# A change to a kernel

A Trainium2 kernel in raw Bass for eight cores. Each change is traced through the code before it is run; then its result is given, and at the end why.

## The inputs

From the reference program:

~~~python
D_MODEL = 1024
BATCH = 2
SEQ = 8192
DEPTH = 2
N_MIXERS = 2
CONV_WIDTH = 31
POOL_WINDOWS = (2, 4, 8, 16)
N_POOL_GROUPS = len(POOL_WINDOWS)
POOL_GROUP_DIM = D_MODEL // N_POOL_GROUPS
D_FF = ((8 * D_MODEL // 3 + 255) // 256) * 256
N_ADA = 6
EPS = 1e-6
N_CONV_LAYERS = (DEPTH + 1) // 2
N_POOL_LAYERS = DEPTH // 2
def setup_inputs(seed: int = 0) -> dict:
    key = jax.random.key(seed)
    ks = iter(jax.random.split(key, 32))
    D, F = D_MODEL, D_FF
    nrm = lambda shape, s: jax.random.normal(next(ks), shape, jnp.float32) * s
    return {
        "x": nrm((BATCH, SEQ, D), 1.0),
        "c": nrm((BATCH, D), 1.0),
        "ada_w": nrm((DEPTH, D, N_ADA * D), 0.5 * D ** -0.5),
        "ada_b": nrm((DEPTH, N_ADA * D), 0.01),
        "norm_mix_g": 1.0 + nrm((DEPTH, D), 0.02),
        "norm_ffn_g": 1.0 + nrm((DEPTH, D), 0.02),
        "conv_w1": nrm((N_CONV_LAYERS, D, 2 * D), D ** -0.5),
        "conv_b1": nrm((N_CONV_LAYERS, 2 * D), 0.01),
        "conv_wdw": nrm((N_CONV_LAYERS, CONV_WIDTH, D), CONV_WIDTH ** -0.5),
        "conv_bdw": nrm((N_CONV_LAYERS, D), 0.01),
        "conv_ln_g": 1.0 + nrm((N_CONV_LAYERS, D), 0.02),
        "conv_ln_b": nrm((N_CONV_LAYERS, D), 0.01),
        "conv_w2": nrm((N_CONV_LAYERS, D, D), D ** -0.5),
        "conv_b2": nrm((N_CONV_LAYERS, D), 0.01),
        "pool_w": nrm((N_POOL_LAYERS, N_POOL_GROUPS, POOL_GROUP_DIM, POOL_GROUP_DIM), POOL_GROUP_DIM ** -0.5),
        "pool_ls": 1.0 + nrm((N_POOL_LAYERS, D), 0.02),
        "ffn_w_gate": nrm((DEPTH, D, F), D ** -0.5),
        "ffn_w_up": nrm((DEPTH, D, F), D ** -0.5),
        "ffn_w_down": nrm((DEPTH, F, D), F ** -0.5),
        "final_g": 1.0 + nrm((D,), 0.02),
    }
~~~

## The kernel

This version passes the check below. Parts that the changes do not touch are left out, as marked.

~~~python
import numpy as np
import contextlib
import concourse.bass as bass
import concourse.mybir as mybir
from concourse.bass_utils import run_bass_kernel_spmd
F32 = mybir.dt.float32
BF16 = mybir.dt.bfloat16
U8 = mybir.dt.uint8
AF = mybir.ActivationFunctionType
ALU = mybir.AluOpType
DSIZE = {F32: 4, BF16: 2, U8: 1}
D = 1024
NCH = 8
# ... lines 14 to 16 left out
TOK = 2048
PH = 8
HB = 6
NB = HB + TOK // PH
NT = NB * PH
TB0 = [0, 54, 106, 158, 210]
TNB = [54, 52, 52, 52, 52]
NTL = len(TB0)
TILES = list(range(NTL))
SKIP = {"a1": 0, "a3": 4, "f0": 4, "pm": 4, "f1": 6, "fin": 6}
# ... lines 27 to 32 stand in the diff
NMAX = PH * max(TNB)
EPS = 1e-6
ADA_BLK = 512
N_ADA_BLK = 6 * D // ADA_BLK
POOL_W = (2, 4, 8, 16)
QB = [12, 13, 13, 13, 13]
# ... lines 39 to 46 left out
class Ev:
    def __init__(self, sem, keys, step=1):
        self.sem = sem
        self.at = {k: step * (i + 1) for i, k in enumerate(keys)}
def blocks(k, j):
    lo = SKIP[k] if j == 0 else 0
    return TB0[j] + lo, TNB[j] - lo
def ncols(k, j):
    return PH * blocks(k, j)[1]
def spread(groups, steps):
    out, s = [], 0
    for g in range(groups):
        k = -(-(steps - s) // (groups - g))
        out.append(list(range(s, s + k)))
        s += k
    return out
PE_LEN = {"mods": 5, "bw": 5, "st": 8, "pw1": 16, "conv": 3, "pw2": 8, "g": 8, "u": 8, "dn": 4, "q": 3, "mix": 5}
CHAIN_LEN = {"st": 0, "rt": 32, "rc": 8, "sc": 5, "ln": 7, "q": 9, "mix": 8, "sq": 3, "xb": 3, "y": 4, "mods": 6}
def weave(base, *tracks):
    out = []
    for n, (t, lo, hi) in enumerate([(base, 0, 1)] + list(tracks)):
        w = [(PE_LEN if n == 0 else CHAIN_LEN).get(s[0], 0) for s in t]
        total, at = max(1, sum(w)), 0
# ... lines 70 to 73 left out
def sq(k, j):
    return [("sq", k, j, c) for c in range(NCH)]
def norm(k, j):
    return [("st", k, j), ("rt", k, j), ("rc", k, j)] + [("sc", k, j, c) for c in range(NCH)]
def lnorm(j):
    return [("st", "a3", j), ("rt", "a3", j), ("rc", "a3", j)] + [("ln", j, c) for c in range(NCH)]
def with_squares(steps, k, j):
    out = []
    for c, s in enumerate(steps):
        out += [s] + ([("sq", k, j, c - 1)] if c else [])
    return out + [("sq", k, j, NCH - 1)]
def ffn_unit(unit, before, k=None):
# ... lines 86 to 90 left out
    for fi, share in enumerate(spread(PIECES[unit[1]][1], len(dn))):
# ... lines 92 to 94 left out
def first_order():
    out = sq("a1", 0) + [("st", "a1", 0), ("rt", "a1", 0), ("rc", "a1", 0), ("mods", 2), ("mods", 3), ("der", 0, "mix")]
    out += [("sc", "a1", 0, c) for c in range(NCH)]
    for j in TILES:
        steps = [("pw1", oc, j) for oc in range(4)]
        for oc in range(4 if j == 0 else 0):
            steps.insert(2 * oc + 1, ("mask", oc))
        if j == 0:
            nxt = sq("a1", 1) + norm("a1", 1)
            steps = [("mods", 0), ("mods", 1), ("der", 0, "sh"), ("bw", 0)] + steps[:4] + [("bw", 1)] + steps[4:]
            out += steps[:8] + nxt[:9] + steps[8:11] + nxt[9:11] + steps[11:] + nxt[11:]
        elif j + 1 < NTL:
            nxt = sq("a1", j + 1) + norm("a1", j + 1)
            out += nxt[:8] + steps[:1] + nxt[8:11] + steps[1:2] + nxt[11:14] + steps[2:3] + nxt[14:17] + steps[3:] + nxt[17:]
# ... lines 109 to 119 stand in the diff
    for i in range(4, 9):
        after[1 + 4 * (i - 4)] += [("mods", i), ("ada", i + 1)]
    after[5].append(("der", 0, "gm"))
    for i, t in enumerate([("xb", j, c) for j in TILES for c in range(NCH)]):
        after[8 + i // 4].append(t)
# ... lines 125 to 141 stand in the diff
            n = 10 + k // 2
            out += [("mods", n), ("ada", n + 1)] + ([("der", 0, "gf")] if k == 3 else [])
        if k == NTL + 1:
            tracks.append(([("wt", 0, 2)], 0, 1))
        pw2 = with_squares([("pw2", k - 1, do) for do in range(NCH)], "f0", k - 1) if 1 <= k <= NTL else []
# ... lines 147 to 150 left out
        base = weave(u, (pw2, 0.1, 1)) if u else pw2
        out += weave(base, *tracks) if base else [s for t in tracks for s in t[0]]
    units = [(0, p, j) for p in range(2, NP - 2) for j in TILES]
    units += [(0, NP - 2, j) for j in range(3)]
    n = 12
    for unit in units:
        _, p, j = unit
        m = []
        if n < 24:
            m = [("mods", n)] + ([("ada", n + 1)] if n < 23 else [])
            if n == 23:
                m += [("der", 1, w) for w in ("mix", "gm", "ffn", "gf")]
            n += 1
        out += weave(ffn_unit(unit, before), (m, 0.5, 0.5))
        if p == 2 and j in (0, 1):
            out.append(("wt", 0, 3 + j))
        elif p == 3 and j == 0:
            out.append(("wt", 0, NP - 1))
        elif p == NP - 2 and j == 0:
            out.append(("pool",))
        before = unit
    units = [(0, NP - 1, 0), (0, NP - 2, 3), (0, NP - 1, 1), (0, NP - 2, 4)] + [(0, NP - 1, j) for j in (2, 3, 4)]
    units += [(1, 0, j) for j in TILES]
    at = {u[2]: i for i, u in enumerate(units) if u[:2] == (0, NP - 1)}
    for u, unit in enumerate(units):
        steps = ffn_unit(unit, before, "pm" if before[:2] == (0, NP - 1) else None)
        tracks = []
# ... lines 178 to 194 left out
        before = unit
# ... lines 196 to 211 left out
def build_nc():
# ... lines 213 to 215 left out
    adaw_d = nc.dram_tensor("adaw", [2, N_ADA_BLK, 128, NCH * ADA_BLK], F32, kind="ExternalInput").ap()
    w1_d = nc.dram_tensor("w1", [4, 128, NCH * 512], F32, kind="ExternalInput").ap()
    wv_d = nc.dram_tensor("wv", [128, NCH * TAP * PH], F32, kind="ExternalInput").ap()
    w2_d = nc.dram_tensor("w2", [128, NCH * D], F32, kind="ExternalInput").ap()
# ... lines 220 to 225 left out
    with contextlib.ExitStack() as st:
# ... lines 227 to 235 left out
        def view(off, shape, dt):
            n = int(np.prod(shape)) * DSIZE[dt]
            a = sb[:, off:off + n].bitcast(dt)
            if len(shape) == 2:
                a = a.rearrange("p (a b) -> p a b", a=shape[0])
            elif len(shape) == 3:
                a = a.rearrange("p (a b c) -> p a b c", a=shape[0], b=shape[1])
            return a
        def cols(buf, n):
            return buf[:, :n].rearrange("p (s b) -> p s b", s=PH)
        X = view(carve(NCH * NT * 4), [NCH, NT], F32)
        UV_off = carve(NCH * NT * 2)
        UV = view(UV_off, [NCH, PH, NB], BF16)
        PVS = view(carve(NPV * 4), [NPV], F32)
        MOD = view(carve(2 * 48 * 4), [2, 48], F32)
        DER = view(carve(2 * 6 * 8 * 4), [2, 6, 8], F32)
        CACT = view(carve(8 * 2), [8], BF16)
        CSIL = view(carve(8 * 4), [8], F32)
        SHB = view(carve(8 * 2), [8], BF16)
        B1E = view(carve(16 * 4), [16], F32)
        EQ = view(carve(16 * 2), [16], BF16)
        ONESD = view(carve(128 * 2), [128], BF16)
        EPSB = view(carve(4), [1], F32)
        RS = [view(carve(NMAX * 4), [NMAX], F32) for _ in range(2)]
        TB = [view(carve(NMAX * 4), [NMAX], F32) for _ in range(2)]
        SG = [view(carve(NMAX * 4), [NMAX], F32) for _ in range(2)]
# ... lines 262 to 264 left out
        HA = view(HA_off, [NCH, NT], BF16)
        SQF = view(HA_off + SLOT, [NCH, 416], BF16)
        MEAN = view(HA_off + SLOT + SQ_BYTES, [416], F32)
        R_off = carve(2 * SLOT + 320)
        W1_off = [R_off, R_off + NCH * 512 * 2, UV_off + 6 * NT * 2, R_off + NCH * 512 * 2]
        W1 = [view(o, [NCH, 512], BF16) for o in W1_off]
        W2 = view(R_off, [NCH, D], BF16)
        SQA = view(R_off + NCH * D * 2, [NCH, 416], BF16)
        CM_off = R_off + NCH * D * 2
# ... lines 274 to 279 stand in the diff
        ring = []
        for b in slot_off:
            ring.append((view(b, [NCH, NF * 128], BF16),
                         view(b + NCH * NF * 128 * 2, [NCH, NF * 128], BF16),
                         view(b + 2 * NCH * NF * 128 * 2, [NF, D], BF16)))
        P_off = slot_off[0]
        PW = view(P_off, [4, 2, 256], BF16)
        BAND = view(P_off + 4096, [4, BANDC], BF16)
        Q = [view(P_off + 4096 + 3520 + i * D * 2, [D], BF16) for i in range(5)]
        SQP = view(P_off + 4096 + 3520 + 5 * D * 2, [NCH, 416], BF16)
        assert 4 * BANDC * 2 <= 3520 and 4096 + 3520 + 5 * D * 2 + SQ_BYTES <= SLOT
        ADA_off = carve(NCH * ADA_BLK * 2)
        ADA = view(ADA_off, [NCH, ADA_BLK], BF16)
        ADA4 = [view(o, [NCH, ADA_BLK], BF16) for o in (UV_off + 4 * NT * 2, ADA_off, HA_off, HA_off + NCH * ADA_BLK * 2)]
        HM = view(ADA_off, [NCH, 416], BF16)
# ... lines 295 to 300 stand in the diff
        def mod_vec(L, v):
            return MOD[:, L, v * 8:(v + 1) * 8]
        def xv(k, j, c):
            t = X[:, c, PH * TB0[j]:PH * (TB0[j] + TNB[j])].rearrange("p (s b) -> p s b", s=PH)
            return t[:, :, TNB[j] - blocks(k, j)[1]:]
        def uv(k, j, c):
            b0, nb = blocks(k, j)
            return UV[:, c, :, b0:b0 + nb]
        ALL = order()
        def of(*kinds):
            return [s for s in ALL if s[0] in kinds]
        PAIR = of("pw1", "g")
        PAIR_I = {s: i for i, s in enumerate(PAIR)}
        OUT = of("conv", "pw2", "dn", "mix")
        BANKED = [t for s in ALL if s[0] in ("mods", "bw", "st", "q", "conv", "pw2", "dn", "mix")
                  for t in ([s, ("var",) + s[1:]] if s[:2] == ("st", "a3") else [s])]
        BANKED_I = {s: i for i, s in enumerate(BANKED)}
        TBS = [s for s in of("sc", "ln") if s[1] != "a1"]
        TBS_I = {s: i for i, s in enumerate(TBS)}
        STS = of("st")
        UNITS = []
        for s in of("g"):
            if s[1:4] not in UNITS:
                UNITS.append(s[1:4])
        UNIT_I = {u: i for i, u in enumerate(UNITS)}
        RING = [(L, p) for L in (0, 1) for p in range(NP)]
        RING_SLOT = [0, 1, 2, 0, 1, 2, 1, 2, 0, 1, 2, 0]
        def sem(name):
            return st.enter_context(nc.semaphore(name))
        d_pv = sem("d_pv")
        d_x = [sem("d_x%d" % j) for j in TILES]
# ... lines 332 to 337 left out
        d_up = [sem("d_up%d" % i) for i in range(3)]
        d_v = [sem("d_v%d" % i) for i in range(3)]
        d_rg = [[sem("d_r%s%d" % (k, i)) for i in range(3)] for k in "gud"]
        d_y = sem("d_y")
        pe_mod = Ev(sem("pe_mod"), of("mods"))
        pe_bw = Ev(sem("pe_bw"), of("bw"))
        pe_stat = Ev(sem("pe_stat"), STS)
        pe_pw1 = Ev(sem("pe_pw1"), of("pw1"))
        pe_g = Ev(sem("pe_g"), of("g"))
        pe_u = Ev(sem("pe_u"), of("u"))
        pe_out = Ev(sem("pe_out"), OUT)
        pe_q = Ev(sem("pe_q"), of("q"))
        act_csil = Ev(sem("act_csil"), [0])
        act_sq = Ev(sem("act_sq"), of("sq"))
        act_mean = Ev(sem("act_mean"), TILES)
        act_rt = Ev(sem("act_rt"), of("rt"))
        act_tb = Ev(sem("act_tb"), TBS)
        act_sg = Ev(sem("act_sg"), PAIR)
        act_v = Ev(sem("act_v"), of("conv"))
        act_xb = Ev(sem("act_xb"), of("xb"))
        act_q = Ev(sem("act_q"), of("q"))
        dve_const = Ev(sem("dve_const"), range(4))
        dve_mod = Ev(sem("dve_mod"), of("mods"))
        dve_b1 = Ev(sem("dve_b1"), of("bw"))
        dve_h = Ev(sem("dve_h"), [s for s in of("sc") if s[1] == "a1"])
        dve_der = Ev(sem("dve_der"), [(L, w) for _, L, k in of("der") for w in ((k, "gm2") if k == "gm" else (k,))])
        dve_var = Ev(sem("dve_var"), [(j, i) for j in TILES for i in range(2)])
        dve_rs = Ev(sem("dve_rs"), of("rc"))
        dve_cen = Ev(sem("dve_cen"), of("ln"))
# ... lines 367 to 372 stand in the diff
        dve_y = Ev(sem("dve_y"), of("y"))
        def slot_of(L, p):
# ... lines 375 to 382 stand in the diff
            return {"a3": ("ln", j, NCH - 1), "fin": ("y", j, NCH - 1)}.get(k, ("sc", k, j, NCH - 1))
        def b1_col(oc, gate):
            return B1E[:, 4 * (oc // 2) + 2 * gate + oc % 2:][:, :1]
# ... lines 386 to 388 left out
        def bank_of(s):
            return PSB[(0, 1, 6, 7)[BANKED_I[s] % 4]]
        def part(j, i):
# ... lines 392 to 394 left out
        def band_own(j, i, g, lo=0):
            rows = PH * QB[j]
            o = 0 if j else PH * 13 + PH * 12 * (0 if i else 1 + lo)
            return BAND[:rows, g, o:o + rows]
        def band_past(j, i, g):
            o = PH * (13 + 3 * 12) + 16 * (2 if (j, i) == (0, 0) else 1 if j == 0 or (j, i) == (1, 0) else 0)
            return BAND[:part(*past(j, i))[1], g, o:o + 16]
        def past(j, i):
            return (j, i - 1) if i or j == 0 else (j - 1, 3)
# ... lines 404 to 425 stand in the diff
                        e.wait_ge(d_ada4[1], 16)
                    if j in (2, 3):
                        e.wait_ge(d_w1[j - 2], 16)
                    a, b = PH * TB0[j], PH * (TB0[j] + TNB[j])
                    e.dma_start(out=X[:, :, a:b], in_=x_d[:, :, a:b]).then_inc(d_x[j], 16)
                up_load(0)
# ... lines 432 to 438 stand in the diff
                    if j in (0, NTL - 1):
                        for c in range(NCH):
                            e.wait_ge(dve_y.sem, dve_y.at["y", j, c])
                            e.dma_start(out=y_d[:, c, a:a + PH * nb].rearrange("p (s b) -> p s b", s=PH),
                                        in_=xv("fin", j, c)).then_inc(d_y, 16)
                    else:
                        e.wait_ge(dve_y.sem, dve_y.at["y", j, NCH - 1])
                        e.dma_start(out=y_d[:, :, a:a + PH * nb], in_=X[:, :, PH * b0:PH * (b0 + nb)]).then_inc(d_y, 16)
                e.wait_ge(d_y, 16 * (NTL - 2 + 2 * NCH))
            @block.gpsimd
            def _(e):
                def ada(i):
                    L, b = divmod(i, N_ADA_BLK)
                    src = adaw_d[L, b].rearrange("p (k c) -> p k c", k=NCH)
                    if i < 4:
                        e.dma_start(out=ADA4[i], in_=src).then_inc(d_ada4[i], 16)
                        return
                    if i == 4:
                        e.wait_ge(pe_mod.sem, pe_mod.at["mods", 1])
                    else:
                        e.wait_ge(pe_mod.sem, pe_mod.at["mods", i - 1])
                    e.dma_start(out=ADA, in_=src).then_inc(d_ada, 16)
                def w1(b):
                    if b == 3:
                        e.wait_ge(pe_pw1.sem, pe_pw1.at["pw1", 3, NTL - 1])
                    e.dma_start(out=W1[b], in_=w1_d[b].rearrange("p (k c) -> p k c", k=NCH)).then_inc(d_w1[b], 16)
# ... lines 465 to 471 stand in the diff
                def weights(L, p):
                    f0, nf = PIECES[p]
                    r = RING.index((L, p))
                    s = RING_SLOT[r]
                    g, u, d = ring[s]
                    if r == 0:
# ... lines 478 to 485 stand in the diff
                    elif r == 8:
                        e.wait_ge(pe_out.sem, pe_out.at["mix", NTL - 1, NCH - 1])
                        e.wait_ge(pe_stat.sem, pe_stat.at["st", "pm", NTL - 1])
                    else:
                        prev = max(i for i in range(r) if RING_SLOT[i] == s)
                        e.wait_ge(pe_out.sem, pe_out.at[("dn",) + RING[prev] + (NTL - 1, NCH - 1)])
# ... lines 492 to 498 left out
                ada(2)
                ada(3)
                e.wait_ge(d_x[0], 16)
                w1(0)
                ada(0)
                ada(1)
                e.wait_ge(d_x[1], 16)
                w1(1)
                e.wait_ge(d_x[NTL - 1], 16)
                e.dma_start(out=WV, in_=wv_d.rearrange("p (a r) -> p a r", r=PH)).then_inc(d_wv, 16)
                w1(2)
                ada(4)
                w1(3)
                w2(0)
                for s in ALL:
                    if s[0] == "ada":
                        ada(s[1])
                    elif s[0] == "w2":
                        w2(s[1])
                    elif s[0] == "wt":
                        weights(s[1], s[2])
                    elif s[0] == "pool":
                        e.wait_ge(pe_out.sem, pe_out.at["dn", 0, NP - 3, NTL - 1, NCH - 1])
# ... lines 522 to 524 left out
            def _(e):
                def bank_free(s):
                    i = BANKED_I[s]
                    if i >= 4:
# ... lines 529 to 535 left out
                        elif t[0] == "conv":
                            e.wait_ge(act_v.sem, act_v.at[t])
# ... lines 538 to 545 left out
                def pair_free(s):
                    i = PAIR_I[s]
                    if i >= 2:
                        t = PAIR[i - 2]
                        if t[0] == "pw1":
                            e.wait_ge(dve_u.sem, dve_u.at[t])
                        else:
                            e.wait_ge(dve_z.sem, dve_z.at[("u",) + t[1:]])
                def mods(s):
# ... lines 555 to 562 left out
                    for jj in range(4):
                        for kc in range(NCH):
                            m = e.matmul(bank_of(s)[:, jj:jj + 1], w[:, kc, jj * 128:(jj + 1) * 128],
                                         CACT[:, kc:kc + 1], start=kc == 0, stop=kc == NCH - 1)
                    m.then_inc(pe_mod.sem, 1)
                def shift_bias(s):
# ... lines 569 to 572 left out
                    for jj in range(4):
                        for kc in range(NCH):
                            m = e.matmul(bank_of(s)[:, jj:jj + 1], W1[b][:, kc, jj * 128:(jj + 1) * 128], SHB[:, kc:kc + 1],
                                         start=kc == 0, stop=kc == NCH - 1)
                    m.then_inc(pe_bw.sem, 1)
                def stat(s):
# ... lines 579 to 583 left out
                    if k == "a3":
                        bank_free(("var", k, j))
                        for c in range(NCH):
                            e.wait_ge(act_sq.sem, act_sq.at["sq", k, j, c])
                            e.matmul(cols(bank_of(s), n), ONESD, uv(k, j, c), start=c == 0, stop=c == NCH - 1)
# ... lines 589 to 595 stand in the diff
                    n = ncols("a1", j)
                    a = PH * TB0[j]
                    w = W1[oc // 2]
                    jj = oc % 2
                    if j == 0:
                        e.wait_ge(d_w1[oc // 2], 16)
                    pair_free(s)
                    pa, pg = pair_banks(s)
                    for kc in range(NCH):
                        if oc == 0:
                            e.wait_ge(dve_h.sem, dve_h.at["sc", "a1", j, kc])
                        e.matmul(pa[:, :n], w[:, kc, jj * 128:(jj + 1) * 128], HA[:, kc, a:a + n],
                                 start=kc == 0, stop=kc == NCH - 1)
                    for kc in range(NCH):
                        m = e.matmul(pg[:, :n], w[:, kc, 256 + jj * 128:256 + (jj + 1) * 128], HA[:, kc, a:a + n],
# ... lines 611 to 625 stand in the diff
                    n = ncols("f0", j)
                    if j == 0 and do == 0:
                        e.wait_ge(d_w2[0], 16)
                        e.wait_ge(d_w2[1], 16)
                    bank_free(s)
                    for kc in range(NCH):
                        if do == 0:
                            e.wait_ge(act_tb.sem, act_tb.at["ln", j, kc])
                        m = e.matmul(cols(bank_of(s), n), W2[:, kc, do * 128:(do + 1) * 128], uv("f0", j, kc),
                                     start=kc == 0, stop=kc == NCH - 1)
                    m.then_inc(pe_out.sem, 1)
                def gate(s):
# ... lines 638 to 643 left out
                    for kc in range(NCH):
                        if p == 0 and fi == 0:
                            e.wait_ge(act_tb.sem, act_tb.at["sc", k, j, kc])
                        m = e.matmul(cols(pair_banks(s)[0], n), ring[slot_of(L, p)][0][:, kc, fi * 128:(fi + 1) * 128],
                                     uv(k, j, kc), start=kc == 0, stop=kc == NCH - 1)
                    m.then_inc(pe_g.sem, 1)
                def up(s):
# ... lines 651 to 655 left out
                    for kc in range(NCH):
                        m = e.matmul(cols(pair_banks(s)[1], n), ring[slot_of(L, p)][1][:, kc, fi * 128:(fi + 1) * 128],
                                     uv(k, j, kc), start=kc == 0, stop=kc == NCH - 1)
                    m.then_inc(pe_u.sem, 1)
                def down(s):
# ... lines 661 to 672 left out
                    m.then_inc(pe_out.sem, 1)
# ... lines 674 to 686 left out
                def mix(s):
# ... lines 688 to 691 left out
                    bank = cols(bank_of(s), n)
                    for i in range(4):
                        if co % 4 == 0:
                            e.wait_ge(act_q.sem, act_q.at["q", j, i, co // 4])
                        b0 = i * QB[j]
                        _, rows, own = part(j, i)
                        twice = j == 0 and i == 0
                        for lo in range(2 if twice else 1):
                            e.matmul(bank[:, :, b0:b0 + QB[j]], own[:rows, co * 128:(co + 1) * 128],
                                     band_own(j, i, g, lo).rearrange("p (s b) -> p s b", s=PH), start=lo == 0, stop=False)
                        _, rows, old = part(*past(j, i))
                        m = e.matmul(bank[:, :, b0:b0 + 2], old[:rows, co * 128:(co + 1) * 128],
                                     band_past(j, i, g).rearrange("p (s b) -> p s b", s=PH), start=False, stop=True)
                    m.then_inc(pe_out.sem, 1)
                for s in ALL:
                    if s[0] == "mods":
                        mods(s)
# ... lines 709 to 712 left out
                    elif s[0] == "pw1":
                        pw1(s)
                    elif s[0] == "conv":
                        conv(s)
# ... lines 717 to 728 left out
            @block.scalar
            def _(e):
                def square(s):
# ... lines 732 to 751 stand in the diff
                        e.wait_ge(dve_x.sem, dve_x.at["dn", 0, NP - 1, j, c])
                    if k == "f1":
                        e.wait_ge(dve_x.sem, dve_x.at["mix", j, c])
# ... lines 755 to 761 stand in the diff
                    rs = rs_buf(k)
                    same = [t for t in of("rt") if rs_buf(t[1]) is rs]
                    i = same.index(s)
                    e.wait_ge(pe_stat.sem, pe_stat.at["st", k, j])
                    if i:
                        t = last_use(*same[i - 1][1:])
# ... lines 768 to 773 left out
                    if k == "a3":
                        e.copy(MEAN[:, :n], bank_of(("st", k, j))[:, :n]).then_inc(act_mean.sem, 1)
                        e.wait_ge(dve_var.sem, dve_var.at[j, 1])
                        e.activation(rs[:, :n], rs[:, :n], AF.Sqrt, bias=EPSB[:, 0:1]).then_inc(act_rt.sem, 1)
                    else:
                        e.activation(rs[:, :n], bank_of(("st", k, j))[:, :n], AF.Sqrt, bias=EPSB[:, 0:1]).then_inc(act_rt.sem, 1)
                def normed(s):
                    _, k, j, c = s
                    n = ncols(k, j)
                    L = 1 if k in ("pm", "f1") else 0
# ... lines 784 to 787 left out
                    src = cols(TB[TBS_I[s] % 2], n)
                    dst = uv(k, j, c)
                    if k == "pm":
# ... lines 791 to 793 left out
                        if j == 0:
                            a = PH * 2
                            e.activation(cols(HM[:, c], a), src[:, :, 0:2], AF.Identity, bias=sh[:, c:c + 1],
                                         scale=gm[:, c:c + 1])
                            src = src[:, :, 2:]
                        src = src.rearrange("p s (i b) -> p s i b", i=4)
                        dst = HM[:, c, a:a + 4 * PH * QB[j]].rearrange("p (i s b) -> p s i b", i=4, s=PH)
                    e.activation(dst, src, AF.Identity, bias=sh[:, c:c + 1], scale=gm[:, c:c + 1]).then_inc(act_tb.sem, 1)
                def ln(s):
                    _, j, c = s
                    n = ncols("a3", j)
                    e.wait_ge(dve_tb.sem, dve_tb.at[s])
                    e.activation(uv("a3", j, c), cols(TB[TBS_I[s] % 2], n), AF.Silu, bias=pv("lnb", c),
                                 scale=pv("lng", c)).then_inc(act_tb.sem, 1)
                def sg_free(s):
                    i = PAIR_I[s]
                    if i >= 2:
                        t = PAIR[i - 2]
                        if t[0] == "pw1":
                            e.wait_ge(dve_u.sem, dve_u.at[t])
# ... lines 814 to 816 left out
                def sigmoid(s):
                    _, oc, j = s
# ... lines 819 to 821 left out
                    if j == 0 and oc % 2 == 0:
                        e.wait_ge(dve_b1.sem, dve_b1.at["bw", oc // 2])
                    e.activation(sg[:, :n], pair_banks(s)[1][:, :n], AF.Sigmoid, bias=b1_col(oc, 1)).then_inc(act_sg.sem, 1)
                def gate(s):
                    n = ncols("f%d" % s[1], s[3])
                    sg = sg_free(s)
# ... lines 828 to 837 stand in the diff
                    if (j, c) == (0, 0):
                        e.wait_ge(dve_der.sem, dve_der.at[0, "gm2"])
                    e.wait_ge(dve_h.sem, dve_h.at["sc", "a1", j, c])
                    e.activation(xv("f0", j, c), xv("f0", j, c), AF.Identity, bias=DER[:, 0, 2, c:c + 1]).then_inc(act_xb.sem, 1)
                def q(s):
                    _, j, i, h = s
                    _, rows, buf = part(j, i)
                    e.wait_ge(pe_q.sem, pe_q.at[s])
                    if j:
                        e.wait_ge(pe_out.sem, pe_out.at["mix", j - 1, NCH - 1])
                    e.copy(buf[:rows, h * 512:(h + 1) * 512], bank_of(s)[:rows, :]).then_inc(act_q.sem, 1)
# ... lines 849 to 851 left out
                for s in ALL:
                    if s[0] == "sq":
# ... lines 854 to 856 left out
                    elif s[0] == "sc" and s in TBS_I:
                        if s == ("sc", "f0", 0, 0):
                            e.wait_ge(dve_der.sem, dve_der.at[0, "ffn"])
# ... lines 860 to 864 left out
                    elif s[0] == "pw1":
# ... lines 866 to 875 left out
            def _(e):
# ... lines 877 to 881 left out
                def derive(s):
                    _, L, which = s
                    b = {"sh": 1, "mix": 3, "gm": 5, "ffn": 9, "gf": 11}[which]
                    e.wait_ge(dve_mod.sem, dve_mod.at["mods", L * N_ADA_BLK + b])
# ... lines 886 to 900 left out
                def bias(s):
                    b = s[1]
                    e.wait_ge(pe_bw.sem, pe_bw.at[s])
                    e.tensor_tensor(B1E[:, 4 * b:4 * b + 4], bank_of(s)[:, 0:4], pv("b1", 4 * b, 4), ALU.add).then_inc(dve_b1.sem, 1)
                def recip(s):
# ... lines 906 to 908 left out
                    if k == "a3":
# ... lines 910 to 912 left out
                        e.tensor_tensor(rs[:, :n], bank_of(("var", k, j))[:, :n], rs[:, :n], ALU.subtract).then_inc(dve_var.sem, 1)
# ... lines 914 to 925 left out
                def scaled(s):
# ... lines 927 to 931 left out
                    e.tensor_tensor(cols(tb, n), xv(k, j, c), cols(rs_buf(k), n), ALU.mult).then_inc(dve_tb.sem, 1)
                def modulated(s):
                    _, k, j, c = s
                    n = ncols(k, j)
                    a = PH * TB0[j]
# ... lines 937 to 940 left out
                    e.scalar_tensor_tensor(cols(HA[:, c, a:a + n], n), xv(k, j, c), DER[:, 0, 0, c:c + 1], cols(rs_buf(k), n),
                                           ALU.mult, ALU.mult).then_inc(dve_h.sem, 1)
                def ln(s):
                    _, j, c = s
                    n = ncols("a3", j)
                    if c == 0:
                        e.wait_ge(dve_rs.sem, dve_rs.at["rc", "a3", j])
                    tb = tb_free(s)
                    e.tensor_tensor(cols(tb, n), uv("a3", j, c), cols(MEAN, n), ALU.subtract).then_inc(dve_cen.sem, 1)
                    e.wait_ge(dve_cen.sem, dve_cen.at[s])
                    e.tensor_tensor(tb[:, :n], tb[:, :n], rs_buf("a3")[:, :n], ALU.mult).then_inc(dve_tb.sem, 1)
                def glu(s):
                    _, oc, j = s
                    n = ncols("a1", j)
                    e.wait_ge(act_sg.sem, act_sg.at[s])
                    e.scalar_tensor_tensor(uv("a1", j, oc), cols(pair_banks(s)[0], n), b1_col(oc, 0),
                                           cols(SG[PAIR_I[s] % 2], n), ALU.add, ALU.mult).then_inc(dve_u.sem, 1)
                def mask(s):
                    c = s[1]
                    e.wait_ge(dve_u.sem, dve_u.at["pw1", c, 0])
                    e.tensor_scalar(UV[:, c, :, 0:HB], UV[:, c, :, 0:HB], pv("mask"), None, ALU.mult).then_inc(dve_mask.sem, 1)
                def conv_matrices(s):
                    _, c, q = s
                    n = TAP // 4
# ... lines 965 to 976 stand in the diff
                    z = Z[UNIT_I[L, p, j] % 2]
                    if s == ("u", 0, 0, 0, 0):
                        e.wait_ge(dve_cm.sem, dve_cm.at["cm", NCH - 1, 3])
# ... lines 980 to 984 left out
                def update(s, k, j, c, gate):
                    n = ncols(k, j)
                    e.wait_ge(pe_out.sem, pe_out.at[s])
                    e.scalar_tensor_tensor(xv(k, j, c), cols(bank_of(s), n), gate, xv(k, j, c), ALU.mult,
                                           ALU.add).then_inc(dve_x.sem, 1)
                def final(s):
# ... lines 991 to 994 left out
                    e.wait_ge(act_sq.sem, act_sq.at["sq", "fin", j, c])
                    e.scalar_tensor_tensor(xv("fin", j, c), xv("fin", j, c), pv("fing", c), cols(RS[0], n), ALU.mult,
                                           ALU.mult).then_inc(dve_y.sem, 1)
                e.memset(ONESD, 1.0 / D).then_inc(dve_const.sem, 1)
# ... lines 999 to 1003 left out
                for s in ALL:
                    if s[0] == "mods":
# ... lines 1006 to 1008 left out
                    elif s[0] == "der":
# ... lines 1010 to 1018 left out
                    elif s[0] == "pw1":
                        glu(s)
                    elif s[0] == "mask":
# ... lines 1022 to 1027 stand in the diff
                        e.wait_ge(act_xb.sem, act_xb.at[("xb",) + s[1:]])
                        update(s, "f0", s[1], s[2], DER[:, 0, 1, s[2]:s[2] + 1])
                    elif s[0] == "u":
                        product(s)
# ... lines 1032 to 1064 left out
def prepare_inputs(x, c, ada_w, ada_b, norm_mix_g, norm_ffn_g, conv_w1, conv_b1, conv_wdw, conv_bdw,
# ... lines 1066 to 1069 left out
    B, S, _ = x.shape
# ... lines 1071 to 1149 left out
def untile(y):
    out = np.empty((TOK // PH, PH, D), np.float32)
    for j in TILES:
        b0, nb = blocks("fin", j)
# ... lines 1154 to 1165 left out
def kernel(**inputs):
    x = inputs["x"]
    B, S, _ = x.shape
# ... lines 1169 to 1173 left out
~~~

## The check

Each version is built for the chip and then run in the instruction-level simulator with its race detector on. The run must end, and the outputs must be finite and agree with the reference within bounds. A version can fail by a data race, a semaphore race, a deadlock, NaN or inf, wrong values, a read of memory that it has not written, or a refusal by the build. The simulator fills memory that was never written with NaN and refuses most reads of bytes that still belong to an earlier tile. The race detector takes semaphore waits and drains, with what follows from them, as order. Queue order serves between TensorE's matmuls and transposes, except in the row-tile case below; on another engine it does not order a compute instruction's write after an earlier compute instruction's read, whatever the distance. It also counts as data races, when nothing orders them, two engines on one PSUM bank and 32-partition quadrant, reads included; two matmuls from different row tiles of one tiling mode into one bank and quadrant; and two Pool instructions in which different Q7 cores both read or both write the same 16 partitions, the cores being counted from each operand's start partition. A wait on an engine's compute instruction covers its earlier compute instructions. Most reads of SBUF or PSUM bytes last written under another tensor's name are refused, padding included.

## Change 1, to the kernel above

~~~diff
--- before.py
+++ after.py
@@ -27,6 +27,8 @@
 NG = 8
 NM = 5
 TAP = NG * NM
+SPLIT = TB0[3]
+HALO = NM - 1
 PIECES = [(0, 4), (4, 4), (8, 4), (12, 4), (16, 3), (19, 3)]
 NP = len(PIECES)
 NF = 4
@@ -109,11 +111,14 @@
         else:
             for oc in range(4):
                 out += steps[oc:oc + 1] + [("cm", oc // 2, 2 * (oc % 2) + q) for q in range(2)]
-    base = [(oc, j) for oc in range(4, NCH) for j in TILES]
+    base = [(oc, j) for oc in (4, 5) for j in TILES]
+    base += [(oc, j) for js in (TILES[:3], TILES[3:]) for oc in (6, 7) for j in js]
     after = {i: [] for i in range(len(base))}
-    for c, at in enumerate(((1, 2), (3, 4), (5, 6), (8, 9), (10, 11), (13, 14), (18, 19))):
+    for c, at in enumerate(((1, 2), (3, 4), (5, 6), (8, 9), (10, 11), (13, 14), (16, 16), (18, 18))):
+        if c in (6, 7):
+            after[at[0] - 1].append(("halo", c))
         for g in range(NG):
-            after[at[g // 4]].append(("conv", c, g))
+            after[at[g // 4]].append(("conv", c, g, 0))
     for c, at in ((2, 3), (3, 5), (4, 7), (5, 10), (6, 12), (7, 15)):
         for q in range(4):
             after[at + q // 2].append(("cm", c, q))
@@ -125,17 +130,20 @@
     for i, (oc, j) in enumerate(base):
         out += [("bw", oc // 2)] if j == 0 and oc % 2 == 0 else []
         out += [("pw1", oc, j)] + ([("mask", oc)] if j == 0 else []) + after[i]
-    return out + [("conv", NCH - 1, g) for g in range(NG)]
+        if i >= 14:
+            out.append(("sq", "a3", 0, i - 14))
+    out += [("conv", 6, g, 1) for g in range(NG)] + sq("a3", 0)[6:] + lnorm(0)[:1]
+    return out + [("conv", 7, g, 1) for g in range(NG)]
 def order():
     out = first_order()
-    out += sq("a3", 0) + [("mods", 9), ("der", 0, "ffn"), ("ada", 10), ("w2", 1), ("wt", 0, 0), ("wt", 0, 1)]
+    out += [("mods", 9), ("der", 0, "ffn"), ("ada", 10), ("w2", 1), ("wt", 0, 0), ("wt", 0, 1)]
     before = None
     for k in range(NTL + 3):
         tracks = []
         if 2 <= k < NTL + 2:
             tracks += [(norm("f0", k - 2)[:2], AFTER, AFTER), (norm("f0", k - 2)[2:], AFTER + 0.1, AFTER + 0.5)]
         if k < NTL:
-            tracks.append((lnorm(k), 0.3 if k > 1 else 0, 0.95))
+            tracks.append((lnorm(k) if k else lnorm(0)[1:], 0.3 if k > 1 else 0, 0.95))
         if k + 1 < NTL:
             tracks.append((sq("a3", k + 1), 0.6, 1))
         if k in (1, 3):
@@ -274,6 +282,7 @@
         CM = [view(CM_off + i * TAP * 256, [TAP, 16, PH], BF16) for i in range(2)]
         UP_off = CM_off + 2 * TAP * 256
         UP = [view(UP_off + i * NG * NB * 2, [NG, NB], BF16) for i in range(3)]
+        UPB = [view(UP_off + 2 * NG * NB * 2 + i * NG * (HALO + NB - SPLIT) * 2, [NG, HALO + NB - SPLIT], BF16) for i in range(2)]
         SQ1 = view(UP_off + NG * NB * 2, [NCH, NMAX], BF16)
         assert UP_off + 3 * NG * NB * 2 <= R_off + 2 * SLOT + 320
         slot_off = [HA_off, R_off + SLOT, R_off]
@@ -295,6 +304,7 @@
         Z_off = carve(2 * NF * 416 * 2)
         Z = [view(Z_off + i * NF * 416 * 2, [NF, 416], BF16) for i in range(2)]
         WV = view(Z_off, [NCH * TAP, PH], BF16)
+        SQZ = view(Z_off, [NCH, 416], BF16)
         PSB = [ps[:, b * 512:(b + 1) * 512] for b in range(8)]
         def pv(name, i=0, n=1):
             return PVS[:, PV[name] + i: PV[name] + i + n]
@@ -367,6 +377,7 @@
         dve_tb = Ev(sem("dve_tb"), TBS)
         dve_u = Ev(sem("dve_u"), of("pw1"))
         dve_mask = Ev(sem("dve_mask"), of("mask"))
+        dve_halo = Ev(sem("dve_halo"), of("halo"))
         dve_cm = Ev(sem("dve_cm"), of("cm"))
         dve_x = Ev(sem("dve_x"), of("pw2", "dn", "mix"))
         dve_z = Ev(sem("dve_z"), of("u"))
@@ -375,8 +386,16 @@
             return RING_SLOT[RING.index((L, p))]
         def ring_need(L, p):
             return 16 * RING_SLOT[:RING.index((L, p)) + 1].count(slot_of(L, p))
-        def sq_buf(k):
+        def sq_buf(k, j):
+            if (k, j) == ("a3", 0):
+                return SQZ
             return {"a1": SQ1, "a3": SQA, "pm": SQP}.get(k, SQF)
+        def up_need(c, h):
+            return 16 * NG * (c // 3 + 1 + h)
+        def conv_part(c, h):
+            if c < 6:
+                return UP[c % 3], 0, HALO, NB
+            return (UPB[c - 6], SPLIT - HALO, SPLIT, NB) if h else (UP[c % 3], 0, HALO, SPLIT)
         def rs_buf(k):
             return RS[1] if k in ("a3", "pm") else RS[0]
         def last_use(k, j):
@@ -404,22 +423,28 @@
         with nc.Block() as block:
             @block.sync
             def _(e):
-                def up_load(c):
-                    e.wait_ge(dve_u.sem, dve_u.at["pw1", c, NTL - 1])
+                def up_load(c, h=0):
+                    part = c >= 6
+                    e.wait_ge(dve_u.sem, dve_u.at["pw1", c, 2 if part and h == 0 else NTL - 1])
                     e.wait_ge(dve_mask.sem, dve_mask.at["mask", c])
                     if c == 0:
                         e.wait_ge(pe_stat.sem, pe_stat.at["st", "a1", NTL - 1])
-                    if c >= 3:
+                    if c >= 3 and h == 0:
                         e.wait_ge(d_v[c % 3], 16 * NG * (c // 3))
+                    if h:
+                        e.wait_ge(d_v[5 % 3], up_need(5, 0))
+                    lo, hi = (SPLIT, NB) if h else (0, SPLIT if part else NB)
+                    buf, b0, _, _ = conv_part(c, h)
                     for g in range(NG):
-                        e.dma_start(out=UP[c % 3][:, g, :],
-                                    in_=UV[16 * g:16 * (g + 1), c].rearrange("p s b -> p (s b)")).then_inc(d_up[c % 3], 16)
-                def v_store(c):
+                        e.dma_start(out=buf[:, g, lo - b0:hi - b0],
+                                    in_=UV[16 * g:16 * (g + 1), c, :, lo:hi]).then_inc(d_up[c % 3], 16)
+                def v_store(c, h=0):
+                    buf, b0, lo, hi = conv_part(c, h)
                     for g in range(NG):
-                        e.wait_ge(act_v.sem, act_v.at["conv", c, g])
+                        e.wait_ge(act_v.sem, act_v.at["conv", c, g, h])
                         if g == 0:
-                            e.wait_ge(d_up[c % 3], 16 * NG * (c // 3 + 1))
-                        e.dma_start(out=UV[16 * g:16 * (g + 1), c, :, 4:NB], in_=UP[c % 3][:, g, 4:NB]).then_inc(d_v[c % 3], 16)
+                            e.wait_ge(d_up[c % 3], up_need(c, h))
+                        e.dma_start(out=UV[16 * g:16 * (g + 1), c, :, lo:hi], in_=buf[:, g, lo - b0:hi - b0]).then_inc(d_v[c % 3], 16)
                 e.dma_start(out=PVS, in_=pv_d).then_inc(d_pv, 16)
                 for j in TILES:
                     if j == 1:
@@ -432,7 +457,11 @@
                 for c in range(1, NCH):
                     up_load(c)
                     v_store(c - 1)
-                v_store(NCH - 1)
+                up_load(6, 1)
+                v_store(7)
+                up_load(7, 1)
+                v_store(6, 1)
+                v_store(7, 1)
                 for j in TILES:
                     b0, nb = blocks("fin", j)
                     a = PH * (b0 - HB)
@@ -465,7 +494,7 @@
                 def w2(h):
                     e.wait_ge(pe_pw1.sem, pe_pw1.at["pw1", 7 if h else 1, NTL - 1])
                     if h == 1:
-                        e.wait_ge(d_v[(NCH - 1) % 3], 16 * NG * ((NCH - 1) // 3 + 1))
+                        e.wait_ge(d_v[(NCH - 1) % 3], up_need(NCH - 1, 0))
                     a = NCH // 2
                     e.dma_start(out=W2[:, a * h:a * (h + 1), :],
                                 in_=w2_d[:, a * h * D:a * (h + 1) * D].rearrange("p (k c) -> p k c", k=a)).then_inc(d_w2[h], 16)
@@ -478,8 +507,8 @@
                         e.wait_ge(pe_pw1.sem, pe_pw1.at["pw1", NCH - 1, NTL - 1])
                     elif r == 1:
                         for c in range(NCH - 3, NCH):
-                            e.wait_ge(d_v[c % 3], 16 * NG * (c // 3 + 1))
-                        e.wait_ge(pe_out.sem, pe_out.at["conv", NCH - 1, NG - 1])
+                            e.wait_ge(d_v[c % 3], up_need(c, 1 if c >= 6 else 0))
+                        e.wait_ge(pe_out.sem, pe_out.at["conv", NCH - 1, NG - 1, 1])
                     elif r == 2:
                         e.wait_ge(pe_out.sem, pe_out.at["pw2", NTL - 1, NCH - 1])
                         e.wait_ge(pe_stat.sem, pe_stat.at["st", "a3", NTL - 1])
@@ -589,7 +618,7 @@
                     bank = bank_of(("var", k, j) if k == "a3" else s)
                     for c in range(NCH):
                         e.wait_ge(act_sq.sem, act_sq.at["sq", k, j, c])
-                        m = e.matmul(bank[:, :n], ONESD, sq_buf(k)[:, c, :n], start=c == 0, stop=c == NCH - 1)
+                        m = e.matmul(bank[:, :n], ONESD, sq_buf(k, j)[:, c, :n], start=c == 0, stop=c == NCH - 1)
                     m.then_inc(pe_stat.sem, 1)
                 def pw1(s):
                     _, oc, j = s
@@ -611,15 +640,17 @@
                                      start=kc == 0, stop=kc == NCH - 1)
                     m.then_inc(pe_pw1.sem, 1)
                 def conv(s):
-                    _, c, g = s
+                    _, c, g, h = s
                     if g == 0:
-                        e.wait_ge(d_up[c % 3], 16 * NG * (c // 3 + 1))
+                        e.wait_ge(d_up[c % 3], up_need(c, h))
                         e.wait_ge(dve_cm.sem, dve_cm.at["cm", c, 3])
+                        if h:
+                            e.wait_ge(dve_halo.sem, dve_halo.at["halo", c])
                     bank_free(s)
-                    n = NB - 4
+                    buf, b0, lo, hi = conv_part(c, h)
                     for m_ in range(NM):
-                        m = e.matmul(bank_of(s)[:, :n], CM[c % 2][:, g * NM + m_].rearrange("p a r -> p (a r)"),
-                                     UP[c % 3][:, g, 4 - m_:NB - m_], start=m_ == 0, stop=m_ == NM - 1)
+                        m = e.matmul(bank_of(s)[:, :hi - lo], CM[c % 2][:, g * NM + m_].rearrange("p a r -> p (a r)"),
+                                     buf[:, g, lo - b0 - m_:hi - b0 - m_], start=m_ == 0, stop=m_ == NM - 1)
                     m.then_inc(pe_out.sem, 1)
                 def pw2(s):
                     _, j, do = s
@@ -732,20 +763,22 @@
                     _, k, j, c = s
                     n = ncols(k, j)
                     if c == 0:
-                        same = [t for t in STS if sq_buf(t[1]) is sq_buf(k)]
+                        same = [t for t in STS if sq_buf(*t[1:]) is sq_buf(k, j)]
                         i = same.index(("st", k, j))
                         if i:
                             e.wait_ge(pe_stat.sem, pe_stat.at[same[i - 1]])
                         if k == "a1":
                             e.wait_ge(d_x[j], 16)
                         if k == "a3" and j == 0:
-                            e.wait_ge(pe_out.sem, pe_out.at["conv", NCH - 1, NG - 1])
+                            e.wait_ge(dve_cm.sem, dve_cm.at["cm", NCH - 1, 3])
+                        if k == "a3" and j == 1:
+                            e.wait_ge(pe_out.sem, pe_out.at["conv", NCH - 1, NG - 1, 1])
                         if k == "f0" and j == 0:
                             e.wait_ge(pe_pw1.sem, pe_pw1.at["pw1", NCH - 1, NTL - 1])
                         if k == "pm" and j == 0:
                             e.wait_ge(pe_out.sem, pe_out.at["dn", 0, NP - 3, NTL - 1, NCH - 1])
                     if k == "a3":
-                        e.wait_ge(d_v[c % 3], 16 * NG * (c // 3 + 1))
+                        e.wait_ge(d_v[c % 3], up_need(c, 1 if c >= 6 and j >= 3 else 0))
                     if k == "f0":
                         e.wait_ge(dve_x.sem, dve_x.at["pw2", j, c])
                     if k == "pm":
@@ -755,7 +788,7 @@
                     if k == "fin":
                         e.wait_ge(dve_x.sem, dve_x.at["dn", 1, NP - 1, j, c])
                     src = uv(k, j, c) if k == "a3" else xv(k, j, c)
-                    e.activation(cols(sq_buf(k)[:, c], n), src, AF.Square).then_inc(act_sq.sem, 1)
+                    e.activation(cols(sq_buf(k, j)[:, c], n), src, AF.Square).then_inc(act_sq.sem, 1)
                 def root(s):
                     _, k, j = s
                     n = ncols(k, j)
@@ -828,10 +861,12 @@
                     e.wait_ge(pe_g.sem, pe_g.at[s])
                     e.activation(sg[:, :n], pair_banks(s)[0][:, :n], AF.Silu).then_inc(act_sg.sem, 1)
                 def conv(s):
-                    _, c, g = s
-                    n = NB - 4
+                    _, c, g, h = s
+                    buf, b0, lo, hi = conv_part(c, h)
                     e.wait_ge(pe_out.sem, pe_out.at[s])
-                    e.activation(UP[c % 3][:, g, 4:NB], bank_of(s)[:, :n], AF.Identity,
+                    if c >= 6 and (g, h) == (0, 0):
+                        e.wait_ge(dve_halo.sem, dve_halo.at["halo", c])
+                    e.activation(buf[:, g, lo - b0:hi - b0], bank_of(s)[:, :hi - lo], AF.Identity,
                                  bias=pv("bdw", c * NG + g)).then_inc(act_v.sem, 1)
                 def x_bias(s):
                     _, j, c = s
@@ -965,12 +1000,18 @@
                     if c == 0 and q == 0:
                         e.wait_ge(d_wv, 16)
                     if c >= 2:
-                        e.wait_ge(pe_out.sem, pe_out.at["conv", c - 2, NG - 1])
+                        e.wait_ge(pe_out.sem, pe_out.at["conv", c - 2, NG - 1, 0])
                     w = WV[:, c * TAP + q * n:c * TAP + (q + 1) * n, :]
                     e.tensor_tensor(CM[c % 2][:, q * n:(q + 1) * n],
                                     w.rearrange("p a (o r) -> p a o r", o=1).to_broadcast([128, n, 16, PH]),
                                     EQ.rearrange("p (o c r) -> p o c r", o=1, r=1).to_broadcast([128, n, 16, PH]),
                                     ALU.mult).then_inc(dve_cm.sem, 1)
+                def halo(s):
+                    c = s[1]
+                    e.wait_ge(d_up[c % 3], up_need(c, 0))
+                    if c == 6:
+                        e.wait_ge(d_v[5 % 3], up_need(5, 0))
+                    e.tensor_copy(UPB[c - 6][:, :, 0:HALO], UP[c % 3][:, :, SPLIT - HALO:SPLIT]).then_inc(dve_halo.sem, 1)
                 def product(s):
                     _, L, p, j, fi = s
                     n = ncols("f%d" % L, j)
@@ -1022,6 +1063,8 @@
                         mask(s)
                     elif s[0] == "cm":
                         conv_matrices(s)
+                    elif s[0] == "halo":
+                        halo(s)
                     elif s[0] == "pw2":
                         if s[2] == 0:
                             e.wait_ge(dve_der.sem, dve_der.at[0, "gm"])
~~~

### Trace

1. Hunks, in order.
- Constants: SPLIT = TB0[3] = 158, HALO = 4.
- first_order: `base` is reordered for oc 6 and 7. `conv` gains a fourth field h, `halo` steps are added, `sq a3 0` moves into the loop tail, and the second halves of conv 6 and 7 come last.
- order: the old `sq("a3", 0)` and the first step of `lnorm(0)` are removed there.
- UPB: two views over the bytes of UP[2].
- SQZ: a view over Z/WV.
- `dve_halo`, `sq_buf(k, j)`, `up_need`, `conv_part`: new names.
- SP: `up_load` and `v_store` take h, with new tail calls.
- Pool: the `w2` and `weights` waits are rewritten.
- PE: stat reads `sq_buf(k, j)`; conv gets h.
- ACT: square waits on `dve_cm` for a3 j=0 and on conv 7 h=1 for j=1; conv gets h.
- DVE: the cm wait is re-keyed and a halo copy is added.

2. Sizes. UP[2] is 8·262·2 = 4192 B. Each UPB is 8·(4+262−158)·2 = 8·108·2 = 1728 B, so the two take 3456 B and fit. SQZ is 8·416·2 = 6656 B, and the carve at Z_off is 2·4·416·2 = 6656 B. WV takes 320·8·2 = 5120 B of those bytes. No new space is carved, so space is settled.

3. Conv shapes. For c=6, h=0: lo=4, hi=158, 154 columns, reading `buf[:, g, 4-m_:158-m_]`, which starts at 0 for m_=4. For h=1: b0=154, lo−b0=4, hi−b0=108, 104 columns, reading from column 0 at m_=4. Columns 0 to 3 of UPB come from `halo`, and columns 4 to 107 from `up_load(6, 1)`. Every byte read has a writer: the h=1 conv waits on d_up at `up_need(6, 1)` = 16·8·4 = 512 and on `dve_halo`. The halo source UP[0][154:158] holds pre-conv values. ACT overwrites it only after `e.wait_ge(dve_halo.sem, dve_halo.at["halo", c])` at (g, h) = (0, 0).

4. Is UP[2] free when UPB is written? c=5 uses UP[2], and its stores raise d_v[2] to 256. `up_need(5, 0)` is 16·8·2 = 256, awaited by `up_load(…, 1)` and by halo 6. Halo 7 follows halo 6 on DVE. That reuse is ordered.

5. The order list by index. `base` has 20 entries: 0–9 are oc 4 and 5; 10–12 are (6, 0..2); 13–15 are (7, 0..2); 16, 17 are (6, 3), (6, 4); 18, 19 are (7, 3), (7, 4).
- conv 5 sits at after[13] and after[14].
- halo 6 is at after[15], conv 6 h=0 at after[16], halo 7 at after[17], conv 7 h=0 at after[18].
- cm 7 comes from `(7, 15)` with `after[at + q // 2]`: q=0,1 at after[15] and q=2,3 at after[16].
- The squares come from `if i >= 14: out.append(("sq", "a3", 0, i - 14))`, so c=0 stands at the end of index 14, c=1 at 15, and so on to c=5 at 19.

6. Can SP always advance? up_load(6) needs pw1 (6, 2), index 12. v_store(5) needs conv 5, index 14. up_load(7) needs (7, 2), index 15. v_store(6) needs conv 6 h=0, index 16. up_load(6, 1) needs (6, 4), index 17. v_store(7) needs index 18, and up_load(7, 1) index 19. Halo 6 at index 15 needs the UP[0] load and d_v[2] at 256, both fed by earlier indices. SP has no inversion of its own.

7. Does the moved square wait on something later than itself? On ACT, `("sq", "a3", 0, 0)` at index 14 has c == 0 and executes `e.wait_ge(dve_cm.sem, dve_cm.at["cm", NCH - 1, 3])`. That is the 32nd and last cm increment, which DVE issues at after[16], two base entries further on. Waiting for a later list entry is harmless only if DVE can get there without ACT.

8. The DVE stream from index 14 on. After its index 14 work it meets `("pw1",) + base[15][…]`, that is pw1 (7, 2). `glu` begins with `e.wait_ge(act_sg.sem, act_sg.at[s])`. Only after that come cm 7 q=0,1 and halo 6, then glu for pw1 (6, 3), which is index 16, then cm 7 q=2,3.

9. Who increments act_sg for pw1 (7, 2)? ACT's `sigmoid`: `e.activation(sg[:, :n], …, AF.Sigmoid, …).then_inc(act_sg.sem, 1)`, reached through `for s in ALL`. ACT's queue is strict FIFO by the Trainium skill's PSUM page, and the list puts pw1 (7, 2) after sq a3 0 0. So ACT stops at the square until cm (7, 3) is done, cm (7, 3) sits behind glu (7, 2) on DVE, and glu (7, 2) needs the sigmoid queued behind the blocked square.

10. Could an earlier count satisfy the wait? `dve_cm = Ev(sem("dve_cm"), of("cm"))` counts in list order by 1. cm 0 and 1 come from the first loop's tail (c = oc // 2, two q per oc), cm 2 to 7 from the table. cm (7, 3) has index 31, value 32, and only its own completion reaches 32. Before index 15 at most 28 increments exist. Nor can act_sg be over-counted: glu (7, 2) needs one more sigmoid than ACT has issued by index 14. The cycle does not depend on timing.

11. Could the left-out lines change the order? Lines 196 to 211 include the end of `order` and are not printed. The printed loops walk ALL on Pool, PE, ACT and DVE, and nothing printed reorders it.

12. Remaining places. `sq_buf(*t[1:])` on STS entries gives (k, j), so it is well-formed. SQA is written first at j=1, whose `st` is the first entry of `same`; the wait on conv 7 g=7 h=1 covers CM beneath it.

13. A second concern is d_v[0]. v_store(6) brings it to 384 and v_store(6, 1) to 512, with no SP wait for 384 between them. On ACT, sq a3 0 6 waits for `up_need(6, 0)` = 384 but stands after all conv (6, g, 1), whose act_v increments release v_store(6, 1). Increments from the second store could help meet a wait meant for the first, if nothing else orders them after the first store's. The DMA page warns of just this for two DMAs in flight sharing one semaphore. For c=7 the same wait precedes conv (7, g, 1) on ACT, so that one is ordered.

14. Weighing. The ring of step 9 is met at base index 14 on every schedule. The shared count of step 13 lies later, past conv 6 h=1, and is never reached. The forecast is a hang with ACT at the first a3 square, DVE at glu (7, 2), and PE and SP stalling behind them.

Verdict before the run: it deadlocks (chance of passing: 3 in 100).

### Result

The version deadlocked.

~~~text
DeadlockException: Deadlock detected!
simulate(): machine quiescent with 5 timeline(s) still parked — deadlock:
  Core 0: DVE waits for ACT, ACT waits for DVE.
  Core 0: DVE is stuck at I-12939 (EventSemaphore, just before kernel.py:991): act_sg (Sem148) is 35 and must be >= 36. ACT I-10984 (Activation, kernel.py:857) would add 1, but comes 5 instructions after I-10979, where ACT is stuck; 224 more instructions would add to it.
  Core 0: ACT is stuck at I-10979 (EventSemaphore, just before kernel.py:791): dve_cm (Sem164) is 28 and must be >= 32. DVE I-12945 (TensorTensor, kernel.py:1005) would add 1, but comes 6 instructions after I-12939, where DVE is stuck; 3 more instructions would add to it.
  Core 0: SP is stuck at I-232 (EventSemaphore, just before kernel.py:439): dve_u (Sem161) is 35 and must be >= 36. DVE I-12940 (TensorScalarPtr, kernel.py:991) would add 1, but comes 1 instruction after I-12939, where DVE is stuck; 4 more instructions would add to it.
  Core 0: PL is stuck at I-399 (EventSemaphore, just before kernel.py:489): pe_mod (Sem135) is 8 and must be >= 9. PE I-2059 (Matmult, kernel.py:594) would add 1, but comes 74 instructions after I-1985, where PE is stuck; 15 more instructions would add to it.
  Core 0: PE is stuck at I-1985 (EventSemaphore, just before kernel.py:652): act_v (Sem149) is 48 and must be >= 49. ACT I-11000 (Activation, kernel.py:869) would add 1, but comes 21 instructions after I-10979, where ACT is stuck; 31 more instructions would add to it.
~~~

## Trying a fix

Steps 7 to 9 hold: ACT at I-10979 has `dve_cm` 28 of 32, DVE at I-12939 has `act_sg` 35 of 36. The squares must stand after cm 7 q=3, so they start at base index 16. Step 13's shared `d_v` count gets an SP wait. Likely also, from index order, `st a3 0` holds banks that conv (7, 2, 1) needs before its `rt`.

~~~diff
--- before.py
+++ after.py
@@ -131,7 +131,7 @@
         out += [("bw", oc // 2)] if j == 0 and oc % 2 == 0 else []
         out += [("pw1", oc, j)] + ([("mask", oc)] if j == 0 else []) + after[i]
-        if i >= 14:
-            out.append(("sq", "a3", 0, i - 14))
-    out += [("conv", 6, g, 1) for g in range(NG)] + sq("a3", 0)[6:] + lnorm(0)[:1]
+        if i >= 16:
+            out.append(("sq", "a3", 0, i - 16))
+    out += [("conv", 6, g, 1) for g in range(NG)] + sq("a3", 0)[4:] + lnorm(0)[:3]
     return out + [("conv", 7, g, 1) for g in range(NG)]
 def order():
@@ -144,5 +144,5 @@
             tracks += [(norm("f0", k - 2)[:2], AFTER, AFTER), (norm("f0", k - 2)[2:], AFTER + 0.1, AFTER + 0.5)]
         if k < NTL:
-            tracks.append((lnorm(k) if k else lnorm(0)[1:], 0.3 if k > 1 else 0, 0.95))
+            tracks.append((lnorm(k) if k else lnorm(0)[3:], 0.3 if k > 1 else 0, 0.95))
         if k + 1 < NTL:
             tracks.append((sq("a3", k + 1), 0.6, 1))
@@ -440,4 +440,6 @@
                                     in_=UV[16 * g:16 * (g + 1), c, :, lo:hi]).then_inc(d_up[c % 3], 16)
                 def v_store(c, h=0):
+                    if h:
+                        e.wait_ge(d_v[c % 3], up_need(c, 0))
                     buf, b0, lo, hi = conv_part(c, h)
                     for g in range(NG):
~~~

Every wait of the first squares now names an earlier list entry. Second-half stores follow the 384 counts of the first halves. Keeping `st`, `rt` and `rc` of a3 0 together frees both statistic banks before conv 7 h=1 reuses them. `MEAN` lies over the end of HA, but the root waits for a stat that follows every pw1 on PE. No space is added. Left-out waits in `root` and `recip`, or another hidden race, are the remaining risk. Chance of passing: 82 in 100.

The patched version passed the check.

The run confirms that the patch cures the ring; it was not run on a chip. The SP wait and the `[:3]` hunk were not tested alone, and the latter guesses at left-out `bank_free` lines. "The squares must stand after cm 7 q=3" is too strict: for the wait as written it is enough that they stand after the sigmoid of pw1 (6, 3), since the glu of that step is the last one ahead of cm 7 q=3 on DVE. The wait itself also asks more than the bytes of square 0 need: square 0 ends at byte 800 of `SQZ`, while cm 7 reads `WV` from byte 4480. Two early squares' overlap with pw1 is given up.

## Why change 1 failed

The deciding rule comes from the code: ACT and DVE each walk `ALL` in order, so a wait placed early on ACT also blocks the later ACT steps that DVE needs. Before the change, the first a3 square came after all of `first_order`, every cm and every sigmoid of pw1 included, so no wait of it could close such a ring.

A chip would hang too, since the waits are real semaphore waits in queue order.

The trace in hindsight. Step 8's placing of glu (7, 2) ahead of cm 7 decided the case, with steps 7, 9 and 10. The order in step 11 rested partly on the left-out end of `order`; the message bears it out. Step 13's second concern is covered in the patched version by the SP wait: the second store's increments come after those that square 6 counts. No run showed a race there. The trace did not take up `lnorm(0)[:1]`, where `rt` is left behind conv 7's second half; the patched version moves `rt` and `rc` ahead of it.

To carry over. When a step with a cross-engine wait is moved earlier in a list that several engines walk in order, check that the awaited increment can be reached without any later step of the waiting engine.
